# A change to a kernel

A Trainium2 kernel in raw Bass for eight cores. Each change is traced through the code before it is run; then its result is given, and at the end why.

## The inputs

From the reference program:

~~~python
D_MODEL = 1024
BATCH = 16
SEQ = 256
DEPTH = 1
DEC_BATCH = 2
DEC_SEQ = 1024
PAST_LEN = 512
GRID_W = 64
ML_HEADS = 4
ML_HEAD_DIM = D_MODEL // ML_HEADS
ML_WIDTH = ML_HEADS * ML_HEAD_DIM
DA_HEADS = 8
DA_HEAD_DIM = D_MODEL // (2 * DA_HEADS)
DA_V_DIM = 2 * DA_HEAD_DIM
DA_QK_WIDTH = 2 * DA_HEADS * DA_HEAD_DIM
DA_WIDTH = DA_HEADS * DA_V_DIM
D_FF = 2816
N_MOD = 9
N_GATE_COLS = 4 * ML_HEADS
CHUNK = 128
Q_BLOCK = 128
ROPE_BASE = 10000.0
EPS = 1e-6
IN_SIZES = (ML_WIDTH, ML_WIDTH, ML_WIDTH, ML_WIDTH, N_GATE_COLS,
            DA_QK_WIDTH, DA_QK_WIDTH, DA_WIDTH, D_MODEL, D_MODEL)
D_IN = 4 * ML_WIDTH + N_GATE_COLS + 2 * DA_QK_WIDTH + DA_WIDTH + 2 * D_MODEL
def setup_inputs(seed: int = 0) -> dict:
    key = jax.random.key(seed)
    ks = iter(jax.random.split(key, 48))
    nrm = lambda shape, s: jax.random.normal(next(ks), shape, jnp.float32) * s
    D, F = D_MODEL, D_FF
    i_b = nrm((DEPTH, 2, 1, ML_HEADS), 0.1)
    f_b = jnp.linspace(3.0, 6.0, ML_HEADS) + nrm((DEPTH, 2, 1, ML_HEADS), 0.1)
    return {
        'x_prompt': nrm((BATCH, SEQ, D), 1.0),
        'x_sample': nrm((DEC_BATCH, DEC_SEQ, D), 1.0),
        'c': nrm((DEC_BATCH, D), 1.0),
        'cache_k': nrm((DEC_BATCH, DEPTH, PAST_LEN, DA_HEADS, 2, DA_HEAD_DIM), 1.0),
        'cache_v': nrm((DEC_BATCH, DEPTH, PAST_LEN, DA_HEADS, DA_V_DIM), 1.0),
        'state_C': nrm((DEC_BATCH, DEPTH, 2, ML_HEADS, ML_HEAD_DIM, ML_HEAD_DIM), 0.05),
        'state_n': nrm((DEC_BATCH, DEPTH, 2, ML_HEADS, ML_HEAD_DIM), 0.1),
        'state_m': nrm((DEC_BATCH, DEPTH, 2, ML_HEADS), 1.0),
        'c_ctx': nrm((D,), 1.0),
        'w_ada': nrm((DEPTH, D, N_MOD * D), 0.5 * D ** -0.5),
        'b_ada': nrm((DEPTH, N_MOD * D), 0.02),
        'g_norm': 1.0 + nrm((DEPTH, 3, D), 0.05),
        'ffn1_w1': nrm((DEPTH, D, F), D ** -0.5),
        'ffn1_w3': nrm((DEPTH, D, F), D ** -0.5),
        'ffn1_w2': nrm((DEPTH, F, D), F ** -0.5),
        'ffn2_w1': nrm((DEPTH, D, F), D ** -0.5),
        'ffn2_w3': nrm((DEPTH, D, F), D ** -0.5),
        'ffn2_w2': nrm((DEPTH, F, D), F ** -0.5),
        'w_in': nrm((DEPTH, D, D_IN), D ** -0.5),
        'b_gate': jnp.concatenate([i_b, f_b], axis=2).reshape(DEPTH, N_GATE_COLS),
        'g_qn': 1.0 + nrm((DEPTH, DA_HEAD_DIM), 0.05),
        'g_kn': 1.0 + nrm((DEPTH, DA_HEAD_DIM), 0.05),
        'lam_q1': nrm((DEPTH, DA_HEAD_DIM), 0.1),
        'lam_k1': nrm((DEPTH, DA_HEAD_DIM), 0.1),
        'lam_q2': nrm((DEPTH, DA_HEAD_DIM), 0.1),
        'lam_k2': nrm((DEPTH, DA_HEAD_DIM), 0.1),
        'g_sub': 1.0 + nrm((DEPTH, DA_V_DIM), 0.05),
        'g_mh': 1.0 + nrm((DEPTH, ML_HEADS, ML_HEAD_DIM), 0.05),
        'w_br_m': nrm((DEPTH, ML_WIDTH, D), ML_WIDTH ** -0.5),
        'w_br_d': nrm((DEPTH, DA_WIDTH, D), DA_WIDTH ** -0.5),
        'w_out': nrm((DEPTH, D, D), D ** -0.5),
    }
~~~

## The kernel

This version passes the check below. Parts that the changes do not touch are left out, as marked.

~~~python
import math
from contextlib import ExitStack
import numpy as np
import concourse.bass as bass
import concourse.mybir as mybir
from concourse.bass_utils import run_bass_kernel_spmd
F32 = mybir.dt.float32
BF16 = mybir.dt.bfloat16
AF = mybir.ActivationFunctionType
ALU = mybir.AluOpType
AX = mybir.AxisListType
D = 1024
KC = 8
# ... lines 14 to 26 left out
CGS = (4, 4, 3, 4, 4, 3)
CG0 = (0, 4, 8, 11, 15, 19)
# ... lines 29 to 40 left out
    I, O = {}, {}
# ... lines 42 to 53 left out
        I[name] = nc.dram_tensor(name, list(shape), F32, kind="ExternalInput").ap()
# ... lines 55 to 60 left out
def allocate(nc, st):
    T = NS()
    def sb(name, shape, dt=F32, stack=st):
        return stack.enter_context(nc.sbuf_tensor(name, list(shape), dt))
    T.ps = [st.enter_context(nc.psum_tensor("ps%d" % i, [128, 512], F32)) for i in range(6)]
    T.pst = [st.enter_context(nc.psum_tensor("pst%d" % i, [128, 1024], BF16)) for i in range(2)]
    for nm in ("idf", "onesf"):
        T.__setattr__(nm, sb(nm, [128, 128]))
    T.idb = sb("idb", [128, 128], BF16)
    T.onesb = sb("onesb", [128, 128], BF16)
    T.mneg = [sb("mneg%d" % d, [128, 128], BF16) for d in range(2)]
    T.eps = sb("epst", [128, 1])
    T.ring = [sb("wring%d" % i, [128, 4096], BF16) for i in range(4)]
    T.stage = [sb("stage%d" % i, [128, D]) for i in range(2)]
    T.sqb = [sb("nm_sqb%d" % i, [128, 1024], BF16) for i in range(4)]
    T.rstd = [sb("nm_rstd%d" % i, [128, 512]) for i in range(2)]
    T.hh = sb("hh", [128, 3, KC, 512], BF16)
    T.x0 = sb("x0", [128, KC, 512])
    T.x1 = sb("x1", [128, KC, 256])
    T.silu_c = sb("silu_c", [128, 16], BF16)
    T.craw = sb("craw", [128, 16])
    T.bada = sb("bada", [128, 72])
    T.gnorm = sb("gnorm", [128, 24])
    T.mods = sb("mods", [128, 72, 2])
    T.modA = sb("modA", [128, 3, KC, 2])
    T.modB = sb("modB", [128, 3, KC, 2])
    T.modG = sb("modG", [128, 3, KC, 2])
    T.perm = sb("a_perm", [128, 128], BF16)
    T.blk = sb("a_blk", [128, 128], BF16)
    T.arena = sb("arena", [128, 106176 // 4])
    def at(off, shape, dt=F32, parts=128):
        n = math.prod(shape)
        w = n if dt == F32 else n // 2
        v = T.arena[0:parts, off // 4:off // 4 + w]
        if dt != F32:
            v = v.bitcast(dt)
        if len(shape) == 1:
            return v
        names = " ".join("abc"[:len(shape)])
        return v.rearrange("p (%s) -> p %s" % (names, names), **dict(zip("abc", shape)))
# ... lines 101 to 109 stand in the diff
    T.mh = [NS(), NS()]
    for B, qk, tk in zip(T.mh, (24576, 43008), (30720, 64000)):
# ... lines 112 to 116 left out
    T.nu = [at(49152 + 512 * i, [256], BF16, 64) for i in range(3)]
    T.colo = at(50688, [7, 64])
    T.colx = at(52480, [7, 64])
    T.Cb = [at(54272 + 1032 * d, [2, 258], BF16) for d in range(2)]
    T.ibc = [at(56336 + 512 * d, [256], BF16) for d in range(2)]
    T.qi = [at(57360 + 1024 * d, [2, 256], BF16) for d in range(2)]
    T.C0 = [at(59408 + 2048 * d, [2, 256]) for d in range(2)]
    T.gmh = at(63504, [8])
    T.n0 = at(63536, [16])
    T.gb = at(63600, [2], F32, 64)
    T.m0s = at(63608, [1], F32, 64)
    T.g1 = at(63616, [12], F32, 64)
    T.nn = at(63664, [32])
    T.r4 = at(63792, [3, 8])
    T.ss = at(63888, [2, 8])
    T.wg = at(64000, [6, KC, 64], BF16)
    T.gmu = at(70144, [1 + 2 * 768], F32, 64)
    T.FX = [at(76296 + 5120 * i, [512 + 768], F32, 64) for i in range(3)]
    T.FO = [at(91656 + 1536 * i, [128 + 256], F32, 64) for i in range(3)]
    T.CO = [at(96264 + 2048 * i, [128 + 256 + 128], F32, 64) for i in range(3)]
    T.WX, T.WO = T.FX[1], T.FX[2]
    T.Dm = [at(76288 + 4608 * i, [6, 384], BF16) for i in range(2)]
    T.kw = [at(85504 + 2048 * u, [2, 2, 256], BF16) for u in range(2)]
    T.sT = [at(89600 + 1536 * u, [2, 384], BF16) for u in range(3)]
    T.h = at(94208, [3, 512])
    T.hn = at(100352, [3, 512], BF16)
    T.junk = at(103424, [256], BF16)
    T.tf = T.rstd
    T.Co = [T.stage[i // 2][:, (i % 2) * 512:(i % 2 + 1) * 512] for i in range(4)]
    T.kcol = [at(104416 + 64 * i, [16]) for i in range(2)]
    T.lamt = at(104544, [4, 64])
    T.lsc = at(105568, [4])
    T.gat = at(105584, [3])
    T.lnq = at(105596, [1])
    T.ra = at(105600, [3, 8])
    T.ss2 = at(105696, [2, 8])
    T.sq = {"q0": T.sqb[0][:, 0:512], "k0": T.sqb[0][:, 512:1024], "k1": T.sqb[1][:, 0:512], "k2": T.sqb[1][:, 512:1024],
            "q1": T.sqb[2][:, 0:256]}
    T.xg = {"q1": T.sqb[2][:, 256:512], "k1": T.sqb[3][:, 0:512], "k2": T.sqb[3][:, 512:1024]}
    T.vst = [at(30816 + 2048 * i, [2, 256]) for i in range(2)]
    T.xraw = [at(34912 + 2048 * i, [512]) for i in range(2)]
    T.v2 = [at(off, [12, 2, 130], BF16) for off in (24576, 43008)]
    T.qT = [at(off, [NOWN], BF16) for off in (39008, 40544)]
    T.kT = [at(off, [1536], BF16) for off in (94688, 82144)]
    T.attT = at(12288, [KC, NOWN], BF16)
    T.Es = at(49248, [2, 12, 256], BF16)
    T.Ep = [at(61536 + 2048 * u, [2, 2, 256], BF16) for u in range(2)]
    T.ckT = at(65632, [8, 512], BF16)
    T.cv = at(73824, [4, 8, 130], BF16)
    T.kn = [at(85216 + 2048 * i, [512]) for i in range(2)]
    T.o = at(89312, [3, 256])
    T.t = [at(92384 + 1024 * i, [256]) for i in range(2)]
    T.ob = at(97760, [3, 256], BF16)
    T.rs = {"q0": at(99296, [512]), "k0": at(101344, [512]), "q1": at(103392, [256])}
    T.cos, T.sin = T.stage
    T.ta, T.tb = T.rstd
    T.mgw = [at(off, [4096], BF16) for off in (24576, 32768, 61440, 69632)]
    T.wow = [at(off, [4096], BF16) for off in (77824, 86016)]
    T.t2 = at(40960, [512])
    T.yT = at(43008, [KC, NOWN], BF16)
    T.sg = [at(55296 + 2048 * i, [512]) for i in range(2)]
    T.t1 = at(59392, [512])
    T.w2f = at(61120, [4 * NFF * 256], BF16)
    return T
def semaphores(nc, st):
    S = NS()
    for nm in (
        "pconst", "vconst",
        "ad_in", "ad_si", "ada", "mod0", "mod", "ad_mm", "ad_ev", "ad_tr", "ad_md",
        "nsq", "nss", "nrt", "nrx", "hh",
        "h1", "h3", "sil", "mul", "o", "res",
# ... lines 188 to 194 stand in the diff
        "g4", "sgm", "y", "wo", "x2",
        "yst",
        "ach", "vch", "pch",
    ):
        S.__setattr__(nm, st.enter_context(nc.semaphore(nm)))
    many = lambda nm, n: [st.enter_context(nc.semaphore("%s%d" % (nm, i))) for i in range(n)]
    S.xld = many("xld", 3)
    S.aw = many("awl", 2)
    S.wr = many("wr", 4)
    S.w2 = many("w2d", 4)
    S.mgw = many("mgw", 4)
    S.wow = many("wow", 2)
    S.nvs = many("nvs", 2)
    S.nks = many("nks", 2)
    S.cl = many("cl", 2)
    S.aw0 = many("aw0", 4)
    S.cst = many("cst", 4)
# ... lines 212 to 218 left out
    for cg in range(6):
# ... lines 220 to 229 left out
    for cg in range(6):
# ... lines 231 to 239 left out
def xpieces(T, g, own):
    if g == 0:
        return [(T.x0, 0, 512)]
    if g == 2:
        return [(T.x2, 0, 512)]
    return [(T.x1, 0, 256)] if own else [(T.x1, 0, 256), (T.x1b, 256, 256)]
# ... lines 246 to 267 left out
def core_tokens(h):
    D = lambda u: [("D", u, h, 0), ("D", u, h, 1)]
    ST = lambda u: [("ST", u, h, 0), ("ST", u, h, 1)]
    return ([("PF", h, 0)] + D(0) + [("S", 0, h), ("KT", 0, h), ("PF", h, 1)] + D(1) + [("S", 1, h), ("AV", 0, h), ("KT", 1, h)]
            + ST(0) + [("SQ", 0, h)] + D(2) + [("IB", h, 0), ("IB", h, 1), ("S", 2, h), ("AV", 1, h)] + ST(1)
            + [("SQ", 1, h), ("AV", 2, h)])
def weave(core, fills):
    out, k = [], 0
    for i, t in enumerate(core):
        while k * len(core) < (i + 1) * len(fills) and k < len(fills):
            out.append(fills[k])
            k += 1
        out.append(t)
# ... lines 281 to 287 stand in the diff
    out = [q[0], kk[0], q[1], ("MS", h, "q0"), kk[1], ("MS", h, "k0"), kk[2], ("MS", h, "q1"), ("KC", h), v[0], ("PM", h, "q1"), v[1],
           ("PM", h, "k1"), v[2], ("PM", h, "k2")]
    return [t for t in out if t]
# ... lines 291 to 298 left out
def mixer_order():
    F = lambda us: [("F",) + u for u in us]
    o = [("F", "o", c, g) for c in range(8) for g in range(2)]
    out = o[:8] + [("GPX",), ("GPO",)] + o[8:] + F(of_head(0, "qkv")) + F(of_head(1, "qk")) + [("GTX",), ("GTO",)] + F(of_head(0, "x"))
    q0, k0, _ = attn_fills(0)
    first = [("F", "av", 0, i) for i in range(6)] + q0 + k0
    rest = [F(of_head(1, "vx")), F(of_head(2, "qkvx")), F(of_head(3, "qkvx")), first]
    for h in range(4):
        core = core_tokens(h)
        if h:
# ... lines 309 to 318 stand in the diff
DTOK = [t for t in ORDER if t[0] in ("PF", "ST", "AV")]
# ... lines 320 to 325 stand in the diff
SQTOK = [[t for t in FILLS if t[0] in ("aq", "ak") and (t[2] == 0) == p] for p in (False, True)]
QKTOK = [t for t in ORDER if t[0] == "PM" or t[0] == "MS" and t[2] != "q1"]
PVTOK = [t for t in FILLS if t[0] == "av" and t[2] < 2]
# ... lines 329 to 332 left out
def qk_count(h, kind):
    return QKTOK.index(("PM" if kind in ("q1", "k1", "k2") else "MS", h, kind)) + 1
def fill_engine(u):
    if u[0] == "av":
# ... lines 337 to 343 left out
    if u[0] == "v":
        return "A"
# ... lines 346 to 358 stand in the diff
    if u[0] == "ak":
        return 512 * u[2], 512
# ... lines 361 to 377 left out
ADA_AT = {k: 3 + (k - 4) * 18 // 13 for k in range(4, 18)}
# ... lines 379 to 381 left out
        self.I, self.O = declare(nc)
        self.T = allocate(nc, st)
        self.S = semaphores(nc, st)
# ... lines 385 to 387 left out
def sp_program(k):
    nc, T, S, I, O = k.nc, k.T, k.S, k.I, k.O
    Y = nc.sync
    Y.dma_start(out=T.craw[:], in_=I["cv"]).then_inc(S.ad_in, 16)
    Y.dma_start(out=T.bada[:], in_=I["b_ada"]).then_inc(S.ad_in, 16)
    Y.dma_start(out=T.gnorm[:], in_=I["g_norm"]).then_inc(S.ad_in, 16)
    c0 = 0
    for g in range(3):
        if g == 1:
            Y.wait_ge(S.aw0[3], 16)
# ... lines 398 to 416 stand in the diff
            Y.dma_start(out=O["nm"][:, d, :], in_=T.g1[32 * d:32 * d + 8, 5:6]).then_inc(S.g_st, 16)
    for t in ORDER:
        if t[0] == "PF" and t[1] < 3:
            h, d = t[1], t[2]
            Y.wait_ge(S.xv, X_AT[t][1])
            Y.dma_start(out=T.C0[d][:], in_=I["sC"][d, h + 1].rearrange("(dc p) v -> p dc v", p=128)).then_inc(S.cl[d], 16)
        elif t[0] == "ST":
            u, h, d = t[1:]
            i = STTOK.index(t)
            e, n = X_AT[t]
# ... lines 427 to 433 stand in the diff
                Y.dma_start(out=T.cos[:], in_=I["rope"][0]).then_inc(S.a_rp, 16)
                Y.dma_start(out=T.sin[:], in_=I["rope"][1]).then_inc(S.a_rp, 16)
        elif t[0] == "F" and t[1] == "av" and t[3] < 2:
            p, u = t[2], t[3]
            Y.wait_ge(S.pv, FILL_AT[t[1:]][1])
            Y.dma_start(out=O["nv"][u * 256:(u + 1) * 256, p * 256:(p + 1) * 256].rearrange("(t p) c -> p t c", p=128),
                        in_=T.vst[u]).then_inc(S.nvs[u], 16)
        elif t[0] == "MS" and t[2] == "k0":
            h = t[1]
            Y.wait_ge(S.qk, qk_count(h, "k0"))
            Y.dma_start(out=O["nkT"][h], in_=T.kn[h % 2]).then_inc(S.nks[h % 2], 16)
    for oc in range(KC):
        Y.wait_ge(S.res, 48 + 2 * oc + 2)
        Y.dma_start(out=O["yT"][oc, :, 0:512], in_=T.x0[:, oc, :]).then_inc(S.yst, 16)
        Y.dma_start(out=O["yT"][oc, :, 512:768], in_=T.x1[:, oc, :]).then_inc(S.yst, 16)
    Y.wait_ge(S.yst, 16 * 16)
    for i in range(4):
        Y.wait_ge(S.cst[i], 64)
    Y.wait_ge(S.g_st, 48)
    for i in range(2):
        Y.wait_ge(S.nvs[i], 64)
        Y.wait_ge(S.nks[i], 64)
def pool_ffn_gate_load(k, run, src, cg, w):
    G, T, S = k.nc.gpsimd, k.T, k.S
    nc = 128 * CGS[cg]
    slot, _ = RING[(run, cg, w)]
    c0 = KC * 128 * CG0[cg]
    G.dma_start(out=T.ring[slot][:, 0:KC * nc], in_=src[:, c0:c0 + KC * nc]).then_inc(S.wr[slot], 16)
def pool_ada_load(k, b):
    G, T, S = k.nc.gpsimd, k.T, k.S
    if b >= 6:
        G.wait_ge(S.ad_mm, b - 5)
    G.dma_start(out=T.aw[b % 2][:].rearrange("p k n -> p (k n)"), in_=k.I["w_ada"][b]).then_inc(S.aw[b % 2], 16)
def pool_ffn1_loads(k):
    G, T, S, I = k.nc.gpsimd, k.T, k.S, k.I
    ada = 4
# ... lines 470 to 479 stand in the diff
            for q in range(4):
                if cg == 4:
                    G.wait_ge(S.o, 6 * (q + 1))
                G.dma_start(out=T.w2[:, q * 2816:(q + 1) * 2816], in_=I["f1w2"][cg // 4, q]).then_inc(S.w2[q], 16)
    while ada < 18:
        pool_ada_load(k, ada)
        ada += 1
def pool_ffn2_loads(k):
    G, T, S, I = k.nc.gpsimd, k.T, k.S, k.I
    for cg in range(6):
        if cg >= 2:
            G.wait_ge(S.h3, 66 + 2 * (CG0[cg - 2] + CGS[cg - 2]))
# ... lines 492 to 495 left out
        if cg == 1:
            G.wait_ge(S.x2, 16)
# ... lines 498 to 500 left out
    G, T, S = k.nc.gpsimd, k.T, k.S
# ... lines 502 to 506 left out
    G.dma_start(out=T.ring[slot][:], in_=k.I["w_ml"][b]).then_inc(S.wr[slot], 16)
def last_fill(b):
    return max(i for i, u in enumerate(FILLS) if block_of(u) == b)
def pool_mixer(k):
    nc, T, S, I = k.nc, k.T, k.S, k.I
    G = nc.gpsimd
    loads = {FILLS[last_fill(b - 4)]: b for b in range(4, 14)}
    for t in ORDER:
        kind = t[0]
        if kind == "F" and t[1:] == ("av", 0, 0):
            G.wait_ge(S.av, ATOK.index(("AV", 2, 2)) + 1)
            G.memset(T.v2[0][:, :, :, 128:130], 1.0).then_inc(S.a_one, 1)
        if kind == "TR" and t[1:] == (3, 1):
            G.wait_ge(S.xv, X_AT[t][1])
            G.wait_ge(S.av, 12)
# ... lines 522 to 524 left out
            G.dma_start(out=T.ckT.rearrange("p a b -> p (a b)"), in_=I["ckT"]).then_inc(S.a_ck, 16)
            G.dma_start(out=T.cv[:, :, :, 0:128].rearrange("p a b c -> p (a b) c"), in_=I["cvv"].rearrange("p (a c) -> p a c", c=128)).then_inc(S.a_ck, 16)
# ... lines 527 to 532 left out
        if kind == "F" and t[1] in ("aq", "ak") and t[3] == 0:
            part, h = t[1][1] + "0", t[2]
            G.wait_ge(S.pv, FILL_AT[t[1:]][1])
            if h:
                G.wait_ge(S.x, XTOK.index(("MS", h - 1, part)) + 1)
            x = T.xraw[part == "k0"]
            G.tensor_tensor(T.sq[part], x, x, ALU.mult).then_inc(S.sqp, 1)
        if kind == "MS" and t[2] == "k0":
            h = t[1]
            G.wait_ge(S.qk, qk_count(h, "k0"))
# ... lines 543 to 547 left out
def pool_program(k):
    nc, T, S, I = k.nc, k.T, k.S, k.I
    G, ch = nc.gpsimd, k.vp
# ... lines 551 to 558 left out
    for i, b in enumerate((0, 2, 1, 3)):
        G.dma_start(out=T.gT[:, b * 4096:(b + 1) * 4096], in_=I["w_ada"][b]).then_inc(S.aw0[i], 16)
        if i % 2:
# ... lines 562 to 573 stand in the diff
        G.memset(t[:, 0:128], 0.0)
    for t in T.CO:
        G.memset(t[:, 0:128], -3.0e38)
        inst = G.memset(t[:, 384:512], -3.0e38)
    inst.then_inc(S.g_pad, 1)
# ... lines 579 to 582 left out
        G.dma_start(out=T.ring[slot][:], in_=I["w_mg"][j]).then_inc(S.wr[slot], 16)
# ... lines 584 to 590 left out
        G.dma_start(out=T.mgw[j], in_=I["w_mg"][4 + j]).then_inc(S.mgw[j], 16)
    G.wait_ge(S.ob, 8)
    for og in range(2):
        G.dma_start(out=T.wow[og], in_=I["w_mg"][8 + og]).then_inc(S.wow[og], 16)
    pool_ffn2_loads(k)
def pe_norm(k, j, n):
# ... lines 597 to 601 left out
    if j == 3:
        E.wait_ge(S.ad_md, 14)
    for i in range(4):
        sqv = T.sqb[i][:].rearrange("p (c n) -> p c n", c=2)
        E.wait_ge(S.nsq, 4 * j + i + 1)
        E.matmul(ps[:, 0:n], T.onesb[:], sqv[:, 0, 0:n], start=(i == 0), stop=False)
        E.matmul(ps[:, 0:n], T.onesb[:], sqv[:, 1, 0:n], start=False, stop=(i == 3)).then_inc(S.nss, 1)
def pe_gate_products(k, i0, i1, before):
    T, S, E = k.T, k.S, k.nc.tensor
    for idx in range(i0, i1):
        fc, g = F1SEQ[idx]
        cg = max(c for c in range(6) if CG0[c] <= fc)
# ... lines 614 to 697 left out
def pe_ffn2(k):
    T, S, E = k.T, k.S, k.nc.tensor
    g3 = T.gT.rearrange("p (f n) -> p f n", f=NFF)
    for i, (fc, g) in enumerate(F2SEQ):
        idx = 66 + i
        cg = max(c for c in range(6) if CG0[c] <= fc)
        j = fc - CG0[cg]
        n = (512, 256)[g]
        if i in (0, 3):
            E.wait_ge(S.hh, 7 + i // 3)
        if i < 3:
            E.wait_ge(S.x2, 12 + 2 * i)
        else:
            E.wait_ge(S.mul, idx - 2)
# ... lines 712 to 722 left out
    for n in range(16):
# ... lines 724 to 733 left out
        for fc in range(NFF):
            if n < 2 and fc == NFF - 1:
                E.wait_ge(S.mul, 66 + 42 + g + 1)
# ... lines 737 to 742 stand in the diff
    if i >= 2:
        e, n = X_AT[XTOK[i - 2]]
        E.wait_ge(S.xa if e == "A" else S.xv, n)
# ... lines 746 to 749 left out
def pe_fill(k, u):
# ... lines 751 to 756 left out
    else:
        E.wait_ge(S.res, 48)
        E.wait_ge(S.hh, 4 + n)
# ... lines 760 to 765 left out
    elif u[0] in ("v", "av"):
        c0 = 256 if u[0] == "v" else (u[1] % 2) * 256
# ... lines 768 to 771 left out
    else:
        if u[0] == "o":
            c0 = (u[1] % 4) * 128
        elif u[0] in ("aq", "ak"):
            c0 = (u[1] % 2) * 256 + (128 if u[0] == "ak" else 0)
        else:
            c0 = u[2] * 128 + (256 * (u[1] % 2) if u[0] == "q" else 0)
# ... lines 779 to 782 left out
def pe_gates_others(k):
    T, S, E = k.T, k.S, k.nc.tensor
    E.wait_ge(S.hh, 6)
    E.wait_ge(S.g_wg, 16)
# ... lines 787 to 805 left out
def pe_rows_out(k, out, r, t0, n, stop):
    T, E = k.T, k.nc.tensor
    for i in range(3):
        inst = E.matmul(out, T.idb[0:64, r:r + 1].to_broadcast([64, 128]), T.nu[i][:, t0:t0 + n], start=(i == 0), stop=stop and i == 2)
# ... lines 810 to 816 stand in the diff
        if kind == "F":
            pe_fill(k, t[1:])
# ... lines 819 to 840 left out
        elif kind == "S":
# ... lines 842 to 846 left out
            if i >= 1:
                E.wait_ge(S.sd, i)
# ... lines 849 to 866 left out
            inst.then_inc(S.x, 1)
        elif kind == "ST":
# ... lines 869 to 875 stand in the diff
                for st in range(2):
                    w = T.kw[u][:, d, st, dc * 128:(dc + 1) * 128]
                    E.matmul(ps[:, dc * 256:(dc + 1) * 256], w, B.vo[:, 2 * u + st, :], start=(st == 0), stop=(st == 1))
                    inst = E.matmul(den[:, dc:dc + 1], w, one, start=(st == 0), stop=(st == 1))
            inst.then_inc(S.x, 1)
        elif kind == "PF":
# ... lines 882 to 888 stand in the diff
            for dc in range(2):
                for f in range(6):
                    w = B.kx[:, d, f, dc * 128:(dc + 1) * 128]
                    E.matmul(ps[:, dc * 256:(dc + 1) * 256], w, B.vx[:, f, :], start=(f == 0), stop=(f == 5))
                    inst = E.matmul(den[:, dc:dc + 1], w, one, start=(f == 0), stop=(f == 5))
            inst.then_inc(S.x, 1)
        elif kind == "AV":
# ... lines 896 to 902 stand in the diff
                E.wait_ge(S.tf, i)
                E.wait_ge(S.nb, i)
            if u == 2:
                E.wait_ge(S.xv, X_AT[("PF", h, 1)][1])
# ... lines 907 to 917 left out
            inst.then_inc(S.av, 1)
# ... lines 919 to 927 left out
        elif kind == "MS":
# ... lines 929 to 931 left out
            E.wait_ge(S.a_ck, 32)
            E.wait_ge(S.sqa if part == "q1" else S.sqp, sq_count(h, part))
            E.matmul(ps[:, 0:n], T.blk[:], T.sq[part], start=True, stop=True).then_inc(S.x, 1)
        elif kind == "PM":
# ... lines 936 to 938 left out
            E.wait_ge(S.a_ck, 32)
            E.wait_ge(S.pa, xg_count(h, part))
            E.matmul(ps[:, 0:n], T.perm[:], T.xg[part], start=True, stop=True).then_inc(S.x, 1)
        elif kind == "KC":
            h = t[1]
            ps = x_bank(k, t).bitcast(F32)
            E.wait_ge(S.sqa, sq_count(h, "k2"))
            for kt in range(8):
                inst = E.matmul(ps[:, 2 * kt:2 * kt + 2], T.sq["k1" if kt < 4 else "k2"][:, (kt % 4) * 128:(kt % 4 + 1) * 128],
                                T.blk[:, 0:128:64], start=True, stop=True)
            inst.then_inc(S.x, 1)
        elif kind == "SC":
            h, i = t[1:]
# ... lines 952 to 958 stand in the diff
            elif i == 2 or i == 4:
                E.wait_ge(S.qk, qk_count(h, "k1" if i == 2 else "k2"))
            if n == 6:
                E.wait_ge(S.a_ck, 64)
# ... lines 963 to 977 left out
        elif kind == "AO":
# ... lines 979 to 984 left out
            else:
                E.wait_ge(S.tf, len(ATOK))
                E.wait_ge(S.nb, len(ATOK))
                E.wait_ge(S.a_one, 3)
            E.wait_ge(S.pv, max(FILL_AT[f][1] for f in FILLS if f[0] == "av" and f[1] == p))
            if u < 2:
                E.wait_ge(S.vb, PVTOK.index(("av", p, u)) + 1)
# ... lines 992 to 1028 left out
def pe_merge(k):
    nc, T, S = k.nc, k.T, k.S
    E = nc.tensor
    for p in MERGE:
        kind, g, oc = p
        t0, n = ((0, 512), (512, 256))[g]
        og, c0 = oc // 4, (oc % 4) * 128
# ... lines 1036 to 1065 left out
def pe_program(k):
# ... lines 1067 to 1072 left out
    for i, b in enumerate((0, 2, 1, 3)):
# ... lines 1074 to 1080 left out
        if i % 2:
            inst.then_inc(S.ada, 1)
# ... lines 1083 to 1086 left out
def act_norm_squares(k, j, g, own, res=None):
    T, S, A = k.T, k.S, k.nc.scalar
    for i in range(4):
        sqv = T.sqb[i][:].rearrange("p (c n) -> p c n", c=2)
        if j:
            A.wait_ge(S.nss, 4 * (j - 1) + i + 1)
        if res is not None:
            A.wait_ge(S.x2, res + 2 * (i + 1))
# ... lines 1095 to 1100 stand in the diff
    A.wait_ge(S.nss, 4 * j + 4)
    if j >= 2:
        A.wait_ge(S.nrx, j - 1)
# ... lines 1104 to 1106 left out
def act_ada(k, b):
    T, S, A = k.T, k.S, k.nc.scalar
    A.wait_ge(S.ad_mm, b - 3)
    if b >= 6:
        A.wait_ge(S.ad_tr, b - 5)
    A.copy(T.arow[b % 2], T.pst[0][:].bitcast(F32)[0:2, 0:512]).then_inc(S.ad_ev, 1)
def act_silu(k, idx, n):
    T, S, A = k.T, k.S, k.nc.scalar
    A.wait_ge(S.h1, idx + 1)
    if idx >= 2:
        A.wait_ge(S.mul, idx - 1)
    A.activation(out=T.sil[idx % 2][:, 0:n], in_=T.ps[2 * (idx % 3)][:, 0:n], func=AF.Silu).then_inc(S.sil, 1)
def act_ffn1(k):
    T, S, A = k.T, k.S, k.nc.scalar
# ... lines 1121 to 1129 stand in the diff
            for b in range(4, 18):
                if ADA_AT[b] == fc:
                    act_ada(k, b)
def act_ffn2(k):
    for i, (fc, g) in enumerate(F2SEQ):
        act_silu(k, 66 + i, (512, 256)[g])
def act_fill(k, u):
# ... lines 1137 to 1143 left out
    if u[0] != "o" and u[1] >= 2:
        A.wait_ge(S.av, ATOK.index(("AV", 2, u[1] - 2)) + 1)
# ... lines 1146 to 1162 left out
def act_attn_unit(k, u, ps):
# ... lines 1164 to 1166 left out
    A.wait_ge(S.a_in, 32)
# ... lines 1168 to 1177 left out
def act_mixer(k):
    T, S, A = k.T, k.S, k.nc.scalar
    for t in ORDER:
# ... lines 1181 to 1196 left out
        elif kind == "GTX":
# ... lines 1198 to 1201 left out
            A.copy(T.colx[:].rearrange("p i r -> p (i r)"), T.pst[1][:].bitcast(F32)[:, 0:448]).then_inc(S.g_cx, 1)
        elif kind == "GTO":
            A.wait_ge(S.g_ao, 1)
            A.copy(T.WO[:, 0:256], T.CO[0][:, 128:384]).then_inc(S.g_wo, 1)
# ... lines 1206 to 1208 left out
            A.copy(T.WO[:, 768:896], T.g1[:, 3:4].to_broadcast([64, 128])).then_inc(S.g_wo, 1)
            A.wait_ge(S.g_to, 1)
            A.copy(T.colo[:].rearrange("p i r -> p (i r)"), T.pst[0][:].bitcast(F32)[:, 0:448]).then_inc(S.g_co, 1)
            A.wait_ge(S.g_co, 1)
            A.wait_ge(S.g_cx, 1)
        elif kind == "D":
# ... lines 1215 to 1217 left out
            A.wait_ge(S.x, XTOK.index(t) + 1)
            if h >= 2:
                A.wait_ge(S.sd, STOK.index(("S", u, h - 2)) + 1)
            A.activation(out=T.Dm[h % 2][:, 2 * u + d, 0:256], in_=ps[:, 0:256], func=AF.Exp, bias=T.colo[:, d, r:r + 1])
            A.activation(out=T.Dm[h % 2][:, 2 * u + d, 256:384], in_=ps[:, 256:384], func=AF.Exp, bias=T.colo[:, 1 - d, r:r + 1]).then_inc(S.xa, 1)
        elif kind == "IB":
            h, d = t[1:]
            ps = T.pst[XTOK.index(t) % 2][:].bitcast(F32)
            r = row(2, h, d)
            A.wait_ge(S.x, XTOK.index(t) + 1)
            if h:
                A.wait_ge(S.qi, 2 * (h - 1) + d + 1)
# ... lines 1230 to 1236 stand in the diff
        elif kind == "AV":
            u, h = t[1:]
            i = ATOK.index(t)
# ... lines 1240 to 1244 left out
        elif kind == "SQ":
            u, h = t[1:]
            A.wait_ge(S.nb, ATOK.index(("AV", u, h)) + 1)
# ... lines 1248 to 1258 left out
        elif kind == "MS":
            h, part = t[1:]
            n = T.sq[part].shape[-1]
            A.wait_ge(S.x, XTOK.index(t) + 1)
            if h:
                A.wait_ge(S.qk, qk_count(h - 1, part))
            A.activation(out=T.rs[part], in_=T.pst[XTOK.index(t) % 2][:].bitcast(F32)[:, 0:n], func=AF.Ln, scale=1.0 / 64.0,
                         bias=T.eps[:, 0:1]).then_inc(S.xa, 1)
            A.wait_ge(S.xa, X_AT[t][1])
# ... lines 1268 to 1271 left out
        elif kind == "KC":
            h = t[1]
            A.wait_ge(S.x, XTOK.index(t) + 1)
            A.activation(out=T.kcol[h % 2], in_=T.pst[XTOK.index(t) % 2][:].bitcast(F32)[:, 0:16], func=AF.Ln, scale=1.0 / 64.0,
                         bias=T.eps[:, 0:1]).then_inc(S.xa, 1)
# ... lines 1277 to 1547 left out
def dve_mixer(k):
    T, S, V, ch = k.T, k.S, k.nc.vector, k.vv
    den = T.ps[5]
# ... lines 1551 to 1559 left out
    V.tensor_reduce(T.lsc[:, 0:2], T.lamt[:, 0:4:2, :], AX.X, ALU.add).then_inc(S.a_lam, 1)
    for t in ORDER:
# ... lines 1562 to 1577 left out
        elif kind == "S":
# ... lines 1579 to 1581 left out
            V.wait_ge(S.xa, X_AT[("D", u, h, 1)][1])
            if h:
                V.wait_ge(S.av, ATOK.index(("AV", u, h - 1)) + 1)
# ... lines 1585 to 1589 left out
            inst.then_inc(S.sd, 1)
        elif kind == "KT":
            u, h = t[1:]
            ps = T.pst[XTOK.index(t) % 2][:]
            V.wait_ge(S.x, XTOK.index(t) + 1)
            if h:
                V.wait_ge(S.x, XTOK.index(("ST", u, h - 1, 1)) + 1)
            for d in range(2):
                r = row(u, h, d)
# ... lines 1599 to 1609 stand in the diff
            V.wait_ge(S.cl[d], 16 * (h + 1))
            if h:
                V.wait_ge(S.av, ATOK.index(("AV", 2, h - 1)) + 1)
# ... lines 1613 to 1615 left out
            V.scalar_tensor_tensor(out=T.Cb[d][:, :, 256], in0=T.n0[:, c:c + 2], scalar=dec, in1=den[:, 0:2],
                                   op0=ALU.mult, op1=ALU.add).then_inc(S.dn, 1)
            V.scalar_tensor_tensor(out=T.Cb[d][:, :, 0:256], in0=T.C0[d][:], scalar=dec,
                                   in1=T.pst[XTOK.index(t) % 2][:].bitcast(F32).rearrange("p (c v) -> p c v", c=2),
                                   op0=ALU.mult, op1=ALU.add).then_inc(S.xv, 1)
        elif kind == "IB":
            h, d = t[1:]
            e, n = X_AT[t]
            V.wait_ge(S.xa, n)
            if h:
                V.wait_ge(S.av, ATOK.index(("AV", 2, h - 1)) + 1)
# ... lines 1627 to 1629 left out
        elif kind == "AV":
            u, h = t[1:]
            i = ATOK.index(t)
            V.wait_ge(S.av, i + 1)
            em = T.colo[:, 2:4, :].rearrange("p t (d r) -> p d t r", d=2)[:, :, :, 4 * u + h]
            r4 = T.r4[:, u, 4:8].rearrange("p (d t) -> p d t", d=2)
            t4 = T.r4[:, u, 0:4].rearrange("p (d t) -> p d t", d=2)
            dv = den[:, 0:4].rearrange("p (d t) -> p d t", d=2)
# ... lines 1638 to 1644 stand in the diff
            if h:
                V.wait_ge(S.hn, h)
# ... lines 1647 to 1651 left out
        elif kind == "HN":
            h = t[1]
            V.wait_ge(S.hr, h + 1)
            if h:
                V.wait_ge(S.x, XTOK.index(("TR", h - 1, 1)) + 1)
# ... lines 1657 to 1660 left out
        elif kind == "TR":
            h, dc = t[1:]
            V.wait_ge(S.x, XTOK.index(t) + 1)
            V.wait_ge(S.pa, max(FILL_AT[f][1] for f in FILLS if f[0] == "o"))
            c = 2 * h + dc
            V.scalar_tensor_tensor(out=T.hmT[:, c, :], in0=T.pst[XTOK.index(t) % 2][:, 0:768], scalar=T.gmh[:, c:c + 1],
                                   in1=T.sgoT[:, c, :], op0=ALU.mult, op1=ALU.mult).then_inc(S.xv, 1)
# ... lines 1668 to 1685 left out
        elif kind == "PM":
            h, part = t[1:]
            n = T.xg[part].shape[-1]
            c0 = 512 if part == "k2" else 0
# ... lines 1690 to 1836 left out
def attention_constants():
    perm = np.zeros((128, 128), np.float32)
# ... lines 1839 to 1842 left out
    blk = np.kron(np.eye(2, dtype=np.float32), np.ones((64, 64), np.float32))
    return np.ascontiguousarray(np.concatenate([perm, blk], axis=1))
def blocks(w, widths):
    out, c0 = [], 0
# ... lines 1847 to 1850 left out
def mixer_weights(w, b):
# ... lines 1852 to 1858 left out
    wg = np.zeros((128, 3, 2, KC, 64), np.float32)
# ... lines 1860 to 1875 left out
def make_in_maps(inp):
    f = lambda a: np.ascontiguousarray(np.asarray(a, dtype=np.float32))
    xp, xs = f(inp["x_prompt"]), f(inp["x_sample"])
    shared = dict(
# ... lines 1880 to 1887 left out
        g_att=np.ascontiguousarray(np.stack([np.tile(f(inp["g_qn"][0]), 2), np.tile(f(inp["g_kn"][0]), 2), f(inp["g_sub"][0])], axis=1)),
        aconst=attention_constants(),
        lamv=f(np.stack([inp["lam_q1"][0], inp["lam_k1"][0], inp["lam_q2"][0], inp["lam_k2"][0]])),
# ... lines 1891 to 1921 left out
def kernel(**inputs):
# ... lines 1923 to 1933 left out
    nn = np.zeros((16, 1, 2, 4, 256), np.float32)
# ... lines 1935 to 1947 left out
~~~

## The check

Each version is built for the chip and then run in the instruction-level simulator with its race detector on. The run must end, and the outputs must be finite and agree with the reference within bounds. A version can fail by a data race, a semaphore race, a deadlock, NaN or inf, wrong values, a read of memory that it has not written, or a refusal by the build. The simulator fills memory that was never written with NaN and refuses most reads of bytes that still belong to an earlier tile. The race detector takes semaphore waits and drains, with what follows from them, as order. Queue order serves between TensorE's matmuls and transposes, except in the row-tile case below; on another engine it does not order a compute instruction's write after an earlier compute instruction's read, whatever the distance. It also counts as data races, when nothing orders them, two engines on one PSUM bank and 32-partition quadrant, reads included; two matmuls from different row tiles of one tiling mode into one bank and quadrant; and two Pool instructions in which different Q7 cores both read or both write the same 16 partitions, the cores being counted from each operand's start partition. A wait on an engine's compute instruction covers its earlier compute instructions. Most reads of SBUF or PSUM bytes last written under another tensor's name are refused, padding included.

## Change 1, to the kernel above

~~~diff
--- before.py
+++ after.py
@@ -101,9 +101,9 @@
     T.gT = at(0, [NFF * 768], BF16)
     T.sil = [at(33792 + 2048 * i, [512]) for i in range(2)]
     T.w2 = at(37888, [NFF * 512], BF16)
-    T.x1b = at(60416, [KC, 256])
-    T.x2 = at(68608, [KC, 512])
-    T.aw = [at(84992 + 8192 * i, [KC, 512], BF16) for i in range(2)]
+    T.aw = [at(60416 + 8192 * i, [KC, 512], BF16) for i in range(2)]
+    T.x1b = at(76800, [KC, 256])
+    T.x2 = at(84992, [KC, 512])
     T.arow = [t[0:2, 0:512] for t in T.stage]
     T.hmT = at(0, [KC, NOWN], BF16)
     T.sgoT = at(12288, [KC, NOWN], BF16)
@@ -188,7 +188,7 @@
         "g_in", "g_wg", "g_pad", "g_nb", "gp", "g_ex", "g_ax", "g_wx", "g_lo", "g_ao", "g_wo", "g_nu", "g_tx", "g_to", "g_cx", "g_co",
         "g_st",
         "pj", "pa", "pv",
-        "x", "xa", "xv", "dn", "s", "sd",
+        "x", "xa", "xv", "dn", "dna", "s", "sd",
         "qi",
         "av", "rr", "tf", "nb", "hr", "hn",
         "a_in", "a_rp", "a_ck", "a_one", "a_lam", "a_lame", "sqa", "sqp", "sa", "sr", "rs", "qk", "kb", "vb", "sc", "ex", "ao", "od", "ar", "ob",
@@ -281,7 +281,7 @@
     return out + fills[k:]
 def attn_fills(h):
     return ([("F", "aq", h, g) for g in range(2)], [("F", "ak", h, g) for g in range(3)],
-            [("F", "av", (h + 1) // 2, i) for i in ((0, 1, 2) if h % 2 else (3, 4, 5)) if h < 7 and h > 0])
+            [("F", "av", (h + 1) // 2, i) for i in {1: (3, 4), 2: (5,), 0: (), 7: ()}.get(h, (0, 1, 2) if h % 2 else (3, 4, 5))])
 def attn_stream(h):
     q, kk, v = attn_fills(h)
     v = v + [None] * 3
@@ -309,10 +309,19 @@
             core = core[:3] + [("HN", h - 1)] + core[3:6] + [("TR", h - 1, 0)] + core[6:8] + [("TR", h - 1, 1)] + core[8:]
         out += weave(core, rest[h])
         out.append(("SQ", 2, h))
-    out += [("HN", 3), ("TR", 3, 0), ("TR", 3, 1)] + [t for t in attn_stream(0) if t[0] != "F"]
+    v = [("F", "av", 1, i) for i in range(3)]
+    out += [("HN", 3), v[0], v[1], ("TR", 3, 0), ("TR", 3, 1), ("MS", 0, "q0"), ("MS", 0, "k0"), v[2], ("MS", 0, "q1"), ("KC", 0),
+            ("PM", 0, "q1"), ("PM", 0, "k1"), ("PM", 0, "k2")]
     for h in range(8):
         out += weave(attn_core(h), attn_stream(h + 1) if h < 7 else [])
     return out + [("SA", 2, 7), ("HA", 7), ("TA", 7)]
+def counted(tokens, engine):
+    n, out = {"A": 0, "V": 0}, {}
+    for t in tokens:
+        e = engine(t)
+        n[e] += 1
+        out[t] = (e, n[e])
+    return out
 ORDER = mixer_order()
 FILLS = [t[1:] for t in ORDER if t[0] == "F"]
 XTOK = [t for t in ORDER if t[0] in ("D", "IB", "KT", "PF", "ST", "TR", "MS", "PM", "KC", "TA")]
@@ -320,6 +329,7 @@
 STOK = [t for t in ORDER if t[0] == "S"]
 ATOK = [t for t in ORDER if t[0] == "AV"]
 STTOK = [t for t in ORDER if t[0] == "ST"]
+DN_AT = counted(DTOK, lambda t: "A" if t[0] == "ST" else "V")
 SCTOK = [t for t in ORDER if t[0] == "SC"]
 AOTOK = [t for t in ORDER if t[0] == "AO"]
 MSTOK = [t for t in ORDER if t[0] == "MS"]
@@ -346,13 +356,6 @@
     return "A" if u[2] % 2 else "V"
 def x_engine(t):
     return "A" if t[0] in ("D", "IB", "ST", "MS", "KC") else "V"
-def counted(tokens, engine):
-    n, out = {"A": 0, "V": 0}, {}
-    for t in tokens:
-        e = engine(t)
-        n[e] += 1
-        out[t] = (e, n[e])
-    return out
 FILL_AT = counted(FILLS, fill_engine)
 X_AT = counted(XTOK, x_engine)
 def unit_tokens(u):
@@ -398,19 +401,18 @@
         for x, o, n in xpieces(T, g, False):
             Y.dma_start(out=x[:].rearrange("p k n -> p (k n)"), in_=I["xT"][:, c0:c0 + KC * n]).then_inc(S.xld[g], 16)
             c0 += KC * n
-    Y.wait_ge(S.hh, 6)
-    Y.wait_ge(S.ad_md, 14)
-    Y.wait_ge(S.g_pad, 1)
+    Y.dma_start(out=T.gat, in_=I["g_att"]).then_inc(S.a_in, 16)
+    Y.dma_start(out=T.lamt.rearrange("p a b -> p (a b)"), in_=I["lamv"].rearrange("a b -> (a b)").partition_broadcast(128)).then_inc(S.a_in, 16)
+    Y.wait_ge(S.ad_mm, 14)
     Y.dma_start(out=T.gb[:], in_=I["b_gate"]).then_inc(S.g_in, 16)
     with nc.allow_non_contiguous_dma(reason="tiny state_m load"):
         Y.dma_start(out=T.m0s[:], in_=I["sm"]).then_inc(S.g_in, 16)
     Y.dma_start(out=T.gmu[:], in_=I["mu"]).then_inc(S.g_in, 16)
     Y.dma_start(out=T.gmh[:], in_=I["g_mh"]).then_inc(S.g_in, 16)
     Y.dma_start(out=T.n0[:], in_=I["sn"]).then_inc(S.g_in, 16)
+    Y.wait_ge(S.o, 48)
     for d in range(2):
         Y.dma_start(out=T.C0[d][:], in_=I["sC"][d, 0].rearrange("(dc p) v -> p dc v", p=128)).then_inc(S.cl[d], 16)
-    Y.dma_start(out=T.gat, in_=I["g_att"]).then_inc(S.a_in, 16)
-    Y.dma_start(out=T.lamt.rearrange("p a b -> p (a b)"), in_=I["lamv"].rearrange("a b -> (a b)").partition_broadcast(128)).then_inc(S.a_in, 16)
     Y.wait_ge(S.g_ao, 1)
     with nc.allow_non_contiguous_dma(reason="tiny state_m store"):
         for d in range(2):
@@ -427,7 +429,7 @@
             Y.wait_ge(S.xa, n)
             Y.dma_start(out=O["nC"][u, d, h].rearrange("(dc p) v -> p dc v", p=128), in_=T.Co[i % 4].rearrange("p (c v) -> p c v", c=2)).then_inc(S.cst[i % 4], 16)
             if t == STTOK[-1]:
-                Y.wait_ge(S.dn, DTOK.index(t) + 1)
+                Y.wait_ge(S.dna, DN_AT[t][1])
                 Y.dma_start(out=O["nnT"], in_=T.nn[:]).then_inc(S.g_st, 16)
                 for j in range(4):
                     Y.wait_ge(S.cst[j], 64)
@@ -470,10 +472,13 @@
     for cg in range(6):
         if cg >= 2:
             G.wait_ge(S.h3, 3 * (CG0[cg - 2] + CGS[cg - 2]))
+        if cg == 1:
+            G.wait_ge(S.xld[1], 32)
+            G.wait_ge(S.xld[2], 16)
         if cg:
             pool_ffn_gate_load(k, "ffn1", I["f1w1"], cg, 0)
             pool_ffn_gate_load(k, "ffn1", I["f1w3"], cg, 1)
-        while ada < 18 and ADA_AT[ada] < CG0[cg] + CGS[cg]:
+        while cg and ada < 18 and ADA_AT[ada] < CG0[cg] + CGS[cg]:
             pool_ada_load(k, ada)
             ada += 1
         if cg == 1 or cg == 4:
@@ -562,12 +567,14 @@
             pool_ffn_gate_load(k, "ffn1", (I["f1w1"], I["f1w3"])[i // 2], 0, i // 2)
     pool_ffn1_loads(k)
     for b in range(4):
+        if b == 2:
+            G.wait_ge(S.ad_mm, 14)
+            G.dma_start(out=T.wg.rearrange("p a b c -> p (a b c)"), in_=I["w_gate"]).then_inc(S.g_wg, 16)
         pool_ml_load(k, b)
+    G.dma_start(out=T.perm[:], in_=I["aconst"][:, 0:128]).then_inc(S.a_ck, 16)
+    G.dma_start(out=T.blk[:], in_=I["aconst"][:, 128:256]).then_inc(S.a_ck, 16)
     G.wait_ge(S.hh, 6)
     G.wait_ge(S.ad_md, 14)
-    G.dma_start(out=T.perm[:], in_=I["aconst"][:, 0:128]).then_inc(S.a_ck, 16)
-    G.dma_start(out=T.blk[:], in_=I["aconst"][:, 128:256]).then_inc(S.a_ck, 16)
-    G.dma_start(out=T.wg.rearrange("p a b c -> p (a b c)"), in_=I["w_gate"]).then_inc(S.g_wg, 16)
     for t in T.FX:
         G.memset(t[:, 0:512], 0.0)
     for t in T.FO:
@@ -737,6 +744,12 @@
             inst = E.matmul(T.ps[n % 6][:, 0:w], wv[:, fc, (oc % 2) * 128:(oc % 2 + 1) * 128],
                             g3[:, fc, g * 512:g * 512 + w], start=(fc == 0), stop=(fc == NFF - 1))
         inst.then_inc(S.o, 1)
+def den_bank(k, t):
+    i = DTOK.index(t)
+    if i:
+        e, n = DN_AT[DTOK[i - 1]]
+        k.nc.tensor.wait_ge(k.S.dna if e == "A" else k.S.dn, n)
+    return k.T.ps[5]
 def x_bank(k, t):
     T, S, E = k.T, k.S, k.nc.tensor
     i = XTOK.index(t)
@@ -810,7 +823,6 @@
     return inst
 def pe_mixer(k):
     T, S, E = k.T, k.S, k.nc.tensor
-    den = T.ps[5]
     one = T.onesb[:, 0:1]
     for t in ORDER:
         kind = t[0]
@@ -869,7 +881,7 @@
             u, h, d = t[1:]
             ps = x_bank(k, t).bitcast(F32)
             B = T.mh[h % 2]
-            E.wait_ge(S.dn, DTOK.index(t))
+            den = den_bank(k, t)
             E.wait_ge(S.xv, X_AT[("KT", u, h)][1])
             E.wait_ge(S.pa, max(FILL_AT[f][1] for f in of_head(h, "v")))
             for dc in range(2):
@@ -882,7 +894,7 @@
             h, d = t[1:]
             ps = x_bank(k, t).bitcast(F32)
             B = T.mh[h % 2]
-            E.wait_ge(S.dn, DTOK.index(t))
+            den = den_bank(k, t)
             if d == 0:
                 for eng, sem in (("A", S.pa), ("V", S.pv)):
                     E.wait_ge(sem, max(FILL_AT[f][1] for f in of_head(h, "x") if FILL_AT[f][0] == eng))
@@ -896,7 +908,7 @@
             u, h = t[1:]
             i = ATOK.index(t)
             B = T.mh[h % 2]
-            E.wait_ge(S.dn, DTOK.index(t))
+            den = den_bank(k, t)
             E.wait_ge(S.sd, STOK.index(("S", u, h)) + 1)
             E.wait_ge(S.pa, max(FILL_AT[f][1] for f in of_head(h, "v")))
             if i:
@@ -952,7 +964,8 @@
             n = SCTOK.index(t)
             if n == 0:
                 E.wait_ge(S.sd, len(STOK))
-                E.wait_ge(S.dn, len(DTOK))
+                E.wait_ge(S.dna, DN_AT[STTOK[-1]][1])
+                E.wait_ge(S.dn, DN_AT[ATOK[-1]][1])
             if i == 0:
                 E.wait_ge(S.qk, qk_count(h, "q0"))
                 E.wait_ge(S.kb, h + 1)
@@ -1095,6 +1108,16 @@
         for x, o, w in xpieces(T, g, own):
             inst = A.activation(out=sqv[:, :, o:o + w], in_=x[:, 2 * i:2 * i + 2, :], func=AF.Square)
         inst.then_inc(S.nsq, 1)
+def act_norm_landed(k, g):
+    T, S, A = k.T, k.S, k.nc.scalar
+    A.wait_ge(S.nss, 4 * g)
+    pieces = xpieces(T, g, False)
+    for p, (x, o, w) in enumerate(pieces):
+        A.wait_ge(S.xld[g], 16 * (p + 1))
+        for i in range(4):
+            inst = A.activation(out=T.sqb[i][:].rearrange("p (c n) -> p c n", c=2)[:, :, o:o + w], in_=x[:, 2 * i:2 * i + 2, :], func=AF.Square)
+            if p == len(pieces) - 1:
+                inst.then_inc(S.nsq, 1)
 def act_norm_root(k, j, n):
     T, S, A = k.T, k.S, k.nc.scalar
     ps = T.pst[j % 2][:].bitcast(F32)
@@ -1121,9 +1144,7 @@
     for idx, (fc, g) in enumerate(F1SEQ):
         act_silu(k, idx, 512)
         if idx in (1, 4):
-            n = (idx + 2) // 3
-            A.wait_ge(S.xld[n], (16, 32, 16)[n])
-            act_norm_squares(k, n, n, False)
+            act_norm_landed(k, (idx + 2) // 3)
         if idx in (2, 5):
             act_norm_root(k, (idx + 1) // 3, 512)
         if g == 2:
@@ -1230,7 +1251,10 @@
             A.activation(out=T.ibc[d][:], in_=ps[:, 0:256], func=AF.Exp, bias=T.colo[:, 6, r:r + 1]).then_inc(S.xa, 1)
         elif kind == "ST":
             i = STTOK.index(t)
+            u, h, d = t[1:]
             A.wait_ge(S.x, XTOK.index(t) + 1)
+            c = ((u * 2 + d) * 4 + h) * 2
+            A.copy(T.nn[:, c:c + 2], T.ps[5][:, 0:2]).then_inc(S.dna, 1)
             if i >= 4:
                 A.wait_ge(S.cst[i % 4], 16 * (i // 4))
             A.copy(T.Co[i % 4], T.pst[XTOK.index(t) % 2][:].bitcast(F32)).then_inc(S.xa, 1)
@@ -1599,11 +1623,6 @@
                 for st in range(2):
                     inst = V.tensor_scalar(T.kw[u][:, d, st, :], ps[:, st * 256:(st + 1) * 256], T.colo[:, 4 + st, r:r + 1], None, ALU.mult)
             inst.then_inc(S.xv, 1)
-        elif kind == "ST":
-            u, h, d = t[1:]
-            V.wait_ge(S.x, XTOK.index(t) + 1)
-            c = ((u * 2 + d) * 4 + h) * 2
-            V.tensor_copy(T.nn[:, c:c + 2], den[:, 0:2]).then_inc(S.dn, 1)
         elif kind == "PF":
             h, d = t[1:]
             V.wait_ge(S.x, XTOK.index(t) + 1)
@@ -1638,7 +1657,7 @@
             ch.inc(V.tensor_tensor(t4, dv, em, ALU.max))
             ch.wait()
             V.scalar_tensor_tensor(out=t4, in0=dv, scalar=-1.0, in1=t4, op0=ALU.mult, op1=ALU.max).then_inc(S.dn, 1)
-            V.wait_ge(S.dn, DTOK.index(t) + 1)
+            V.wait_ge(S.dn, DN_AT[t][1])
             V.reciprocal(T.r4[:, u, 4:8], T.r4[:, u, 0:4]).then_inc(S.rr, 1)
             V.wait_ge(S.rr, i + 1)
             V.wait_ge(S.tf, i + 1)
~~~

### Trace

1. The diff, in order.
   - Arena: `aw` moves to 60416 and 68608, `x1b` to 76800, `x2` to 84992.
   - New semaphore `dna`.
   - `attn_fills` and `mixer_order` move av pair 1, items 0 to 2, ahead of the attention loop.
   - `counted` moves up; `DN_AT` is added.
   - SP: `gat`/`lamt` loads first, gate loads after `S.ad_mm` 14, `C0` after `S.o` 48; the final `nn` store waits on `dna`.
   - Pool: `xld` waits at cg 1, no ada load in cg 0, `wg` between ml loads 1 and 2, `perm`/`blk` earlier.
   - PE: `den_bank` for ST, PF and AV; SC waits on both counters.
   - ACT: `act_norm_landed` replaces a full wait plus squares; the ST copy of `ps[5]` into `nn` moves from DVE to ACT.
   - DVE: ST branch removed, AV waits on `DN_AT`.

2. Arena sums. `w2` ends at 37888 + 22528 = 60416. `aw` covers 60416..68608 and 68608..76800, `x1b` 76800..84992, `x2` 84992..101376. They do not overlap each other, and the end is the old one.

3. Do the early gate loads hit live bytes? `gb`, `m0s`, `gmh` and `n0` lie in 63504..63612, `wg` in 64000..70144 and `gmu` in 70144..76292, all inside `aw`. `act_ada` waits `S.ad_mm` at `b - 3`, so block 17 is count 14, and 14 means the last read of `aw` is done. Both SP and Pool wait for 14. `C0` starts at 59408, below `w2`'s end, and waits additionally for `S.o` 48. The Pool loop reloads w2 quarters at 6, 12, 18 and 24; two such halves make 48, matching `S.res` 48. Closed.

4. `gat` and `lamt` lie at 104544..105596, above `x2` and `CO` (end 102408). No printed FFN1 buffer uses them. The FX, FO and CO memsets still follow `hh` 6 and `ad_md` 14, after the reads of `x1b`, `x2` and `aw`. `perm` and `blk` have tensors of their own. Closed.

5. Could Pool lock up? At cg 1 it waits for `xld[1]` 32 and `xld[2]` 16. SP issues those after `aw0[3]`, whose DMA Pool issued earlier. Block 4 is used at fc 3, and its load follows only cg 1's loads; block 6 needs `ad_mm` 1, which block 4 gives. The wait for `ad_mm` 14 before ml load 2 follows all ada loads. No cycle is visible.

6. The den bank. `DTOK` contains PF, ST and AV; `DN_AT` counts ST on `dna` and the others on `dn`. A PF makes one `dn` increment and an AV one. For the first token `den_bank` has no wait; a token after an ST waits for `dna`, otherwise for `dn`. Since PE waits for each predecessor in turn, earlier readers are covered. For the last store, 16 STs give `dna` 16, and this also covers earlier `nn` writes on ACT. SC waits for `dna` 16 and for AV(2,3)'s `dn`. ACT may read PSUM, and waits for `S.x` first. Closed.

7. Moved av fills. Pair 1 now receives 0, 1, 2 in the tail, 3 and 4 in stream 1, 5 in stream 2: six, none repeated. `v2[1]` spans 43008..49248, over head 3's buffer and 96 bytes of `nu[0]`. These fills follow AV(2,3), for which DVE waits `S.av` 12, so PE's reads are over; `IB` reads by DVE are passed through PE as well. The ring block's last pair-1 item remains item 5. Lines of `block_of` and the v2 copies are left out; nothing printed contradicts the move.

8. `act_norm_landed`, g = 1. `xpieces(T, 1, False)` gives `x1` and `x1b`. SP issues two DMAs back to back, both with `.then_inc(S.xld[g], 16)`, and no wait stands between them. ACT runs p = 0: `A.wait_ge(S.xld[g], 16 * (p + 1))`, a wait for 16, then reads `x1`. Can 16 be reached by something other than the first DMA? The Trainium skill's DMA page says completion is not FIFO per issuing engine, and that with two DMAs in flight on one semaphore the later one's early engine completions can fill the count. So `x1b`'s increments can satisfy the wait while `x1` is still landing.

9. Does another wait already order both DMAs before ACT reaches it? ACT comes there at idx 1 after `S.h1` 2, which needs the first gate products. Those use cg 0, whose ring loads Pool issued before its new `xld` waits. `A.wait_ge(S.nss, 4)` concerns norm 0 only. Pool's wait for 32 is at cg 1, and no printed line carries it to ACT before p = 0. The removed line waited `(16, 32, 16)[n]`, hence 32 for n = 1, the complete count. Not closed: the wait for 16 is ambiguous, with 32 possible in total.

10. Rest of that function. For p = 0, four squares go to columns 0..255; for p = 1, four more to 256..511, each incrementing `nsq`, and an increment covers ACT's earlier p = 0 writes. `nss` 4g means PE has read the old squares. For g = 2 there is one piece and one DMA, count 16. Only g = 1, p = 0 is at fault.

11. Weighing. Memory moves, den counters and token order close. What remains is the intermediate wait of 16 on `xld[1]` with two unordered DMAs in flight on it; it stands structurally in the code. The unordered read of `x1` is its consequence, the ambiguous wait its cause. The forecast is a semaphore race reported on `xld1`; the remaining doubt is whether the detector accepts two same-queue DMAs as ordered.

Verdict before the run: it fails with a semaphore race (chance of passing: 27 in 100).

### Result

The version failed with a semaphore race.

~~~text
SemaphoreRace: Activation (I-8912) waits for semaphore $186 xld1 >= 16, which can be met by SP (I-48) (incremented it to 16) and also by SP (I-49) (incremented it to 32): on hardware the wait may pass after either.
~~~

## Trying a fix

Step 8 found this fault: Activation's I-8912 is the p = 0 wait for `xld1` at 16, and SP's I-48 and I-49 are the `x1` and `x1b` loads. The second load must be issued only after the first has landed; a wait in SP's loop keeps every count.

~~~diff
--- before.py
+++ after.py
@@ -400,4 +400,6 @@
             Y.wait_ge(S.aw0[3], 16)
         for x, o, n in xpieces(T, g, False):
+            if o:
+                Y.wait_ge(S.xld[g], 16)
             Y.dma_start(out=x[:].rearrange("p k n -> p (k n)"), in_=I["xT"][:, c0:c0 + KC * n]).then_inc(S.xld[g], 16)
             c0 += KC * n
~~~

Only `x1b` has a nonzero offset, so one wait is added. Its increment then follows all 16 counts of the `x1` load, and a wait for 16 can mean only that load; the waits for 32 keep their total. The `x1` load depends on nothing after it, so no deadlock arises, and no semaphore or byte is added. The remaining risk is a second fault hidden by the first, in the early gate loads, the `dna` counts or the moved av fills, whose neighbouring lines are partly left out. Chance of passing: 77 in 100.

The patched version passed the check.

The run confirms that the patch cures the fault: the increment for `x1b` now comes after the 16 that ACT's wait counts. Not run on a chip. All printed hunks stay, but `x1b`, `x2`, `gat`, `lamt` and what SP issues after them now wait until `x1` has landed, so that overlap is given up. A semaphore of its own for `x1b` would keep it, with Pool's wait for 32 at `cg == 1` and ACT's wait for p = 1 adapted.

## Why change 1 failed

The Trainium skill's DMA page gives the rule: completion is not FIFO per issuing engine, and with two DMAs in flight on one semaphore the later one's early engine completions can fill the count. The removed line asked for `(16, 32, 16)[n]`, the full total for norm 1, which protected the earlier kernel.

A chip could be harmed too: the page reports stale partitions read on trn2 from this pattern. This kernel on a chip: not run.

The trace in hindsight. The forecast was right. Steps 8 and 9 decided it, and they hold. The arena sums recount to 60416, 76800, 84992 and 101376.

Step 3 leans on left-out lines for where `ad_mm` is raised, step 7 on the left-out `block_of` and v2 code, as it admits, and step 9 on the left-out `F1SEQ`. The result settles step 11's open doubt: two DMAs on one queue do not count as ordered for this wait. The message says nothing of the other closings. The patched version keeps every hunk of the change, Pool's new waits on `xld[1]` and `xld[2]` in step 5 included, and passed with them together.

To carry over. When a wait for the total of several DMAs on one semaphore is split into waits for partial counts, check that each count can be met only by the DMAs that it is meant to count. If a later DMA on the semaphore could be in flight together with them, give it a semaphore of its own, or issue it only after a wait for them.
